# A change to a kernel

A Trainium2 kernel in raw Bass. Each change is traced through the code before it is run; then its result is given, and at the end why.

## The inputs

From the reference program:

~~~python
D_MODEL = 1024
BATCH = 1
SEQ = 256
DEPTH = 2
GRID_W = 64
CTX_LEN = 256
BLOCK = 128
WINDOW = 128
ROPE_THETA = 10000.0
A_HQ = 8
A_HKV = 2
A_HD = 64
B_H = 4
B_HD = 64
B_VD = 2 * B_HD
C_HQ = 8
C_HKV = 2
C_HD = 128
N_EXPERTS = 16
N_GROUPS = 4
EXPERTS_PER_GROUP = N_EXPERTS // N_GROUPS
TOP_K = 2
D_EXPERT = 512
N_EVEN = (DEPTH + 1) // 2
N_ODD = DEPTH // 2
ALPHA = (2 * DEPTH) ** 0.25
BETA = (8 * DEPTH) ** -0.25
LN_EPS = 1e-5
QK_EPS = 1e-6
SUBLN_EPS = 1e-5
EVEN_SPLITS = (A_HQ * A_HD, A_HKV * A_HD, A_HKV * A_HD, B_H * 2 * B_HD, B_H * 2 * B_HD, B_H * B_VD)
EVEN_IN = sum(EVEN_SPLITS)
EVEN_OUT = A_HQ * A_HD + B_H * B_VD
ODD_SPLITS = (C_HQ * C_HD, C_HKV * C_HD, C_HKV * C_HD)
ODD_IN = sum(ODD_SPLITS)
ODD_OUT = C_HQ * C_HD
DEPTH_2 = 4
N_MIXERS = 3
N_META = 16
NORM_EPS = 1e-6
FOX_HEADS = 16
FOX_HEAD_DIM = D_MODEL // FOX_HEADS
FOX_Q_BLOCK = 128
FOX_IN = 4 * D_MODEL + FOX_HEADS
GLA_HEADS = 4
GLA_DK = D_MODEL // 2 // GLA_HEADS
GLA_GATE_RANK = 16
def setup_inputs(seed=0):
    out = dict(first_inputs(seed))
    for name, value in second_inputs(seed + 1).items():
        if name != "x":
            out[name + "_2"] = value
    return out
def setup_inputs(seed=0):
    import zlib
    import numpy as np
    out = dict(_drawn_inputs(seed))
    spreads = {}
    factors = {'sink_logits': 8.0,
     'lam_k1': 8.0,
     'lam_q2': 5.041,
     'lam_k2': 6.836,
     'subln_g': 5.642,
     'q_norm_g': 8.0,
     'k_norm_g': 8.0,
     'fox_q_gain_2': 8.0,
     'fox_k_gain_2': 8.0,
     'gla_o_gain_2': 4.885,
     'gdn_o_gain_2': 7.314}
    for name, (base, spread) in spreads.items():
        noise = np.random.default_rng([zlib.crc32(name.encode()), seed]).standard_normal(out[name].shape)
        drawn = base * np.exp(spread * noise) if base else spread * noise
        out[name] = jnp.asarray(drawn.astype(out[name].dtype))
    for name, factor in factors.items():
        out[name] = (out[name] * factor).astype(out[name].dtype)
    return out
~~~

## The kernel

This version passes the check below. Parts that the changes do not touch are left out, as marked.

~~~python
from contextlib import ExitStack
import numpy as np
import concourse.bass as bass
from concourse import mybir
F32 = mybir.dt.float32
F32R = mybir.dt.float32r
U32 = mybir.dt.uint32
ACT = mybir.ActivationFunctionType
ALU = mybir.AluOpType
AX_X = mybir.AxisListType.X
P = 128
D = 1024
# ... lines 13 to 29 left out
TILES2 = [(0, META), (META, 128), (META + 128, 128)]
# ... lines 31 to 34 left out
WIDE = 256
LEVELS = 7
# ... lines 37 to 55 left out
    token = np.arange(P)[:, None, None] + P * np.arange(4)[None, :, None]
# ... lines 57 to 69 left out
        half, q = divmod(r, quarter)
# ... lines 71 to 103 left out
    def __init__(self, sem, numbers):
        self.sem, self.numbers, self.n = sem, numbers, 0
    def mark(self, *name):
        self.n += 1
        self.numbers[name] = self.n
        return 1
    def at(self, *name):
        return self.numbers.get(name, 1)
class Core:
    def __init__(self, nc, ctx, dram, values):
        self.nc, self.ctx, self.dram, self.values = nc, ctx, dram, values
        with ExitStack() as scope:
            self.ring = scope.enter_context(nc.sbuf_tensor("ring", [P, SLOTS, SLOT], F32))
# ... lines 117 to 132 left out
        with ExitStack() as scope:
            self.room = scope.enter_context(nc.sbuf_tensor("room", [P, self.room_size], F32))
# ... lines 135 to 155 left out
        self.rs_rows = self.stat[:].rearrange("p a t -> p (a t)")[:, 3 * T2:3 * T2 + 4]
        self.ps = ctx.enter_context(nc.psum_tensor("ps", [P, 8, 512], F32))
        self.ring_full = [self.sem(f"ring_full{j}") for j in range(SLOTS)]
        self.mm_done = self.sem("mm_done")
# ... lines 160 to 191 left out
    def count(self, name):
        if name not in self.counts:
            self.counts[name] = Count(self.sem(name), self.values.setdefault(name, {}))
        return self.counts[name]
# ... lines 196 to 198 left out
        at, n = SMALL_AT[name]
        return self.small[0:rows, at:at + n]
    def carve(self, sizes, reserve=0):
        at, out = 0, {}
# ... lines 203 to 219 left out
        at = view.offset - self.room[:].offset
# ... lines 221 to 250 left out
    def __init__(self, count, stage):
        self.count, self.stage = count, stage
    def mark(self, *name):
        return self.count.mark(self.stage, *name)
    def at(self, *name):
        return self.count.at(self.stage, *name)
class Stage:
    def __init__(self, core):
        self.c = core
        core.uid += 1
        kind = type(self).__name__
        self.pe, self.act, self.dve = (StageCount(core.count(f"{kind}_{e}"), core.uid) for e in ("tensor", "scalar", "vector"))
        self.tensor_done, self.scalar_done, self.vector_done = (x.count.sem for x in (self.pe, self.act, self.dve))
# ... lines 264 to 273 left out
    def pool(self, pool):
        pass
# ... lines 276 to 281 left out
    def __init__(self, core, first, n, at=None, banks=(4, 5, 7), turned=6):
        assert n % self.FOUR == 0
        self.c, self.first, self.n, self.banks, self.turned = core, first, n, banks, turned
        self.g0 = core.plan([1] * n)
        self.f0 = core.finished - n
        self.m0, self.b0 = first // self.FOUR, core.mod_batches
        core.mod_batches += 1
        if at is None:
            at = core.room_size - 2 * WIDE
        self.rows = core.room[:, at:at + 2 * WIDE].rearrange("p (j m) -> p j m", j=2)
        self.pick = core.room[:, at - 2 * self.FOUR:at]
# ... lines 293 to 350 left out
        ps = c.ps[:, self.turned, 0:4 * self.n].rearrange("p (c s) -> p c s", s=2)
# ... lines 352 to 355 left out
        for scale in (8, 32, 56, 80):
# ... lines 357 to 359 left out
                   .then_inc(done.count.sem, done.mark("scale"))
# ... lines 361 to 366 left out
    def __init__(self, core):
        super().__init__(core)
        self.slots = ModSlots(core, 0, 8, at=8)
# ... lines 370 to 389 left out
    def __init__(self, core, src, sources, items, parts, scaled):
        super().__init__(core)
        self.scaled = scaled
        self.src, self.sources, self.items = src, sources, items
        self.parts = parts
        self.t0 = min(it[4] for it in items)
        self.t1 = max(it[4] + it[5] for it in items)
        self.L0 = core.splits
        core.splits += 2 * len(sources)
        self.f0 = core.finished
        self.g0 = core.plan([sum(1 for it in items if it[0] == s) for s in range(len(sources))])
# ... lines 401 to 404 left out
        _, kind, lo, n, t0, tn, _ = self.items[i]
# ... lines 406 to 412 left out
        for i, (s, kind, lo, n, t0, tn, _) in enumerate(self.items):
# ... lines 414 to 457 left out
        dst, gain, factor = self.scaled
        dve.tensor_scalar(dst, gain, factor, None, ALU.mult).then_inc(self.vector_done, self.dve.mark("scaled"))
# ... lines 460 to 469 left out
def move_to(dst, scale=1.0):
# ... lines 471 to 474 left out
        return act.activation(dst, ps, ACT.Copy, scale=scale)
# ... lines 476 to 479 left out
def feature_items(dst, slots, t0, tn, scale=1.0, first=0):
# ... lines 481 to 485 left out
def token_items(dst, slots, tiles, lo=0, n=WIDE, at=0):
    out = []
    for j, s in enumerate(slots):
        for t, (t0, tn) in enumerate(tiles):
            out.append((s, "token", lo, n, t0, tn, move_to(dst[0:tn, t, at + j * WIDE:at + j * WIDE + n])))
    return out
class OddHeads(Stage):
    SIDE, SUMS, COLUMNS, TURNED = 4, 0, 1, 2
    def __init__(self, core, Q, K, sq_q, sq_k, gain, root, column, rs, tmp, mods):
        super().__init__(core)
        self.Q, self.K, self.sq_q, self.sq_k, self.gain, self.root, self.column, self.rs, self.tmp = Q, K, sq_q, sq_k, gain, root, column, rs, tmp
        self.mods = mods
        self.rotated = Q + [x[:, CTX:T1] for x in K]
        self.pooled = core.count("rotated")
        at = min(range(len(EPS)), key=lambda j: abs(EPS[j] / QK_EPS - 1.0))
        self.eps = core.s("eps")[:, at:at + 1]
    def tensor(self, pe):
# ... lines 503 to 514 left out
        for i, x in enumerate(self.rotated):
# ... lines 516 to 521 left out
            if i == 1:
                pe.wait_ge(self.vector_done, self.dve.at("root"))
                pe.wait_ge(self.scalar_done, self.act.at("rs"))
                for h in range(len(self.K)):
                    for q in range(self.SIDE):
                        one = c.s("ident")[:, 32 * q + h:32 * q + h + 1].to_broadcast([P, P])
# ... lines 528 to 571 left out
    def pool(self, pool):
        for i, x in enumerate(self.rotated):
            pool.wait_ge(self.tensor_done, self.pe.at("turned", i))
            pool.tensor_tensor(x, x, self.c.s("cos128"), ALU.mult).then_inc(self.pooled.sem, self.pooled.mark(i))
class HeadRoots(Stage):
    HEADS, SIDE = 4, 4
    def __init__(self, core, heads, gain, eps, sq, root, column, after, mods):
        super().__init__(core)
        self.heads, self.gain, self.sq, self.root, self.column, self.after, self.mods = heads, gain, sq, root, column, after, mods
        at = min(range(len(EPS)), key=lambda j: abs(EPS[j] * after * after / eps - 1.0))
        self.eps = core.s("eps")[:, at:at + 1]
    def tensor(self, pe):
# ... lines 584 to 594 left out
        for h in range(self.HEADS):
            for q in range(self.SIDE):
                one = c.s("ident")[:, 32 * q + h:32 * q + h + 1].to_broadcast([P, P])
# ... lines 598 to 623 left out
class Attention(Stage):
    def __init__(self, core, items, p, s, pT, cols, mods=None, single=0):
        super().__init__(core)
        self.items, self.p, self.sb, self.pT, self.cols = items, p, s, pT, cols
        self.M = max(len(it["maps"]) for it in items)
        self.depth, self.depth_of_banks = p.shape[1] // self.M, 4 // self.M
        self.mods, self.single, self.steps = mods, single, single - 4
        self.buffers = [(0, 1) if self.pair(i) else (i % 2,) for i in range(len(items))]
        self.sunk = core.count("sunk")
# ... lines 633 to 652 left out
        for half in range(2):
# ... lines 654 to 768 left out
    def vector(self, dve):
# ... lines 770 to 775 left out
        for step in range(self.steps_through(1)):
            if self.mods and step == self.steps + 2:
                self.mods.finish(dve, self.dve)
            if step < N:
                i, it = step, self.items[step]
                R, K = it["rows"], it["keys"]
# ... lines 782 to 798 left out
                        ins = dve.tensor_tensor(col[:, 2:3], col[:, 2:3], it["scale"], ALU.mult)
                    ins.then_inc(self.vector_done, self.dve.mark("max", i, m))
            for i in self.due(step, 1):
                it = self.items[i]
                R, K, M = it["rows"], it["keys"], len(it["maps"])
# ... lines 804 to 828 left out
    def scalar(self, act):
        c, N = self.c, len(self.items)
        for step in range(self.steps_through(3)):
            if step < N:
                i, it = step, self.items[step]
                R, K = it["rows"], it["keys"]
# ... lines 835 to 876 left out
class WindowAttention(Attention):
    def __init__(self, core, items, p, s, pT, cols, mods, single, wide, sinks):
        super().__init__(core, items, p, s, pT, cols, mods, single)
        self.wide, self.sinks = wide, sinks
# ... lines 881 to 886 left out
        for q, at in enumerate((384, 256)):
# ... lines 888 to 890 left out
    def pool(self, pool):
        pool.wait_ge(self.vector_done, self.dve.at("sinks"))
        for i in range(self.single):
            K = self.items[i]["keys"]
            for m in range(2):
                if self.earlier(i, m):
                    pool.wait_ge(self.scalar_done, self.act.at("exp", *self.earlier(i, m)))
                pool.tensor_copy(self.sb[:, self.home(i, m), K:K + 1], self.items[i]["sink"][m]).then_inc(self.sunk.sem, self.sunk.mark(i, m))
class CausalAttention(Attention):
    SECOND_ON_VECTOR = True
    def __init__(self, core, items, p, s, pT, cols, causal, quads):
        super().__init__(core, items, p, s, pT, cols)
        self.causal, self.quads = causal, quads
# ... lines 904 to 907 left out
        ins = dve.tensor_copy(self.causal[:, n:T2], c.s("causal"))
# ... lines 909 to 917 left out
    def __init__(self, core, layer, which, streams, nxt, shift_to=None, mods=None):
        super().__init__(core)
        self.prepare(layer, which, streams, nxt, shift_to)
        self.mods = mods
    def prepare(self, layer, which, streams, nxt, shift_to):
        c = self.c
        self.layer, self.which, self.streams, self.nxt, self.shift_to = layer, which, streams, nxt, shift_to
        self.t0, self.tn = streams[0][1], 256 * len(streams)
# ... lines 926 to 935 left out
        at = self.t0 if self.shift_to is None else self.shift_to
# ... lines 937 to 1056 left out
class Router(Stage):
    flows = True
    def __init__(self, core, behind, layer, t0, tn, m):
        super().__init__(core)
        self.behind, self.layer, self.t0, self.tn, self.nt, self.m = behind, layer, t0, tn, tn // P, m
        behind.next = self
        self.cleared = core.count("cleared")
# ... lines 1064 to 1066 left out
    def pool(self, pool):
        pool.wait_ge(self.behind.vector_done, self.behind.dve.at("normed", 0))
        pool.memset(self.c.slot_tokens, 0.0).then_inc(self.cleared.sem, self.cleared.mark(self.layer))
        pool.wait_ge(self.cleared.sem, self.cleared.at(self.layer))
    def tensor(self, pe):
        c, nt, ln = self.c, self.nt, self.behind
        at = SMALL_AT["w_router"][0]
# ... lines 1074 to 1203 left out
                dve.tensor_scalar(self.m["slots"][:, 2 * t + j, :], c.s("slots"), place[:, j, t:t + 1], None, ALU.is_equal)\
# ... lines 1205 to 1214 left out
class FeedForward(Stage):
    def __init__(self, core, t0, tn, groups, gate, up, down, gates=0):
        super().__init__(core)
        self.t0, self.tn, self.N = t0, tn, groups
        self.src = {"G": gate, "U": up, "D": down}
        self.gates = gates
        self.R = (groups - 2) // 2
# ... lines 1222 to 1251 left out
    def at(v, i, per_round):
        return v if i is None else v + i * per_round
    def load(self, sp, kind, n, i=None):
        c, g = self.c, self.g0 + self.pos(kind, n)
        offset = (lambda size: (n // 2) * size) if i is None else (lambda size: i * size + (n // 2) * size)
        if i is None:
            sem, count = c.release[g - SLOTS]
# ... lines 1259 to 1262 left out
        dst = c.ring[:, g % SLOTS, :].rearrange("p (k m) -> p k m", k=src.shape[1])
# ... lines 1264 to 1281 left out
        c, tn = self.c, self.tn
# ... lines 1283 to 1331 left out
    def scalar(self, act):
        c, tn = self.c, self.tn
# ... lines 1334 to 1342 left out
        def silu(n, i=None):
# ... lines 1344 to 1383 left out
        c, tn = self.c, self.tn
# ... lines 1385 to 1416 left out
        def add(n, js, i=None):
# ... lines 1418 to 1451 left out
class Experts(FeedForward):
# ... lines 1453 to 1547 left out
        at = self.at
# ... lines 1549 to 1570 left out
        def rows(e, half, i=None):
# ... lines 1572 to 1635 left out
    def gathered_scalar(self, act):
        c, N, nt, at = self.c, self.N, self.nt, self.at
# ... lines 1638 to 1647 left out
        def silu(n, i=None):
# ... lines 1649 to 1652 left out
        def xhi(e, half, i=None):
# ... lines 1654 to 1702 left out
        half = self.mods.n // 2
# ... lines 1704 to 1716 left out
        c, N, nt, at = self.c, self.N, self.nt, self.at
# ... lines 1718 to 1726 left out
        def xlo(e, half, i=None):
# ... lines 1728 to 1778 left out
class Move:
    def __init__(self, engine, fn, then=None):
        self.engine, self.fn, self.then = engine, fn, then
class Normed(Stage):
    ROOT_BANK = 4
    def normed(self, gain, T, parts, sq, ready):
        self.gain, self.T, self.tn, self.parts, self.sq, self.ready = gain, T, T.stop - T.start, parts, sq, ready
        self.rs = self.c.rs[:, 0:self.tn]
    def split_scalar(self, act):
        c = self.c
        for k in range(KC):
# ... lines 1790 to 1793 left out
            act.activation(self.sq[k], c.X[:, k, self.T], ACT.Square).then_inc(self.scalar_done, self.act.mark("sq", k))
# ... lines 1795 to 1800 left out
    def sums_tensor(self, pe):
        c = self.c
        for k in range(KC):
            g = k % 4
            pe.wait_ge(self.scalar_done, self.act.at("sq", k))
# ... lines 1806 to 1825 left out
class Stream:
    def stream(self, core, sources, items):
        self.sources, self.items = sources, items
# ... lines 1829 to 1843 left out
        for half in range(2):
# ... lines 1845 to 1849 left out
        for half in halves:
# ... lines 1851 to 1855 left out
        _, kind, lo, n, t0, tn, _ = self.items[i]
        rows, cols = (n, tn) if kind == "feature" else (tn, n)
        return self.c.ps[0:rows, i % 4, 0:cols]
    def moved(self, i):
        engine = self.items[i][6].engine
        return (self.vector_done, self.dve.at("moved", i)) if engine == "vector" else (self.scalar_done, self.act.at("moved", i))
    def product(self, pe, i, first_chunk):
        c = self.c
        s, kind, lo, n, t0, tn, _ = self.items[i]
# ... lines 1865 to 1876 left out
        mm.then_inc(c.mm_done, 1)
    def vacated(self, i):
# ... lines 1879 to 1884 stand in the diff
            self.buffer_free(act, i)
            act.wait_ge(self.c.mm_done, self.f0 + i + 1)
            move.fn(act, self.out(i)).then_inc(self.scalar_done, self.act.mark("moved", i))
        elif move.then:
            act.wait_ge(self.vector_done, self.dve.at("moved", i))
            move.then(act)
        s = self.items[i][0]
        if self.last_of[s] == i and s + SPLIT_SLOTS < len(self.sources):
            self.upper(act, s + SPLIT_SLOTS)
    def move_vector(self, dve, i):
        move = self.items[i][6]
# ... lines 1896 to 1901 stand in the diff
class OutNorm(Stream, LayerNorm):
    def __init__(self, core, src, parts, sources, layer, streams, nxt, attention=None):
        Stage.__init__(self, core)
        self.attention = attention
        if attention:
            attention.follow, self.flows = self, True
        self.prepare(layer, 0, streams, nxt, None)
        move = lambda k: lambda dve, ps: self.z(dve, k, ps)
        items = [(s, "feature", m * P, P, self.t0, self.tn, Move("vector", move(2 * s + m))) for s in range(4) for m in range(2)]
        self.stream(core, sources, items)
        self.src, self.parts = src, parts
    def summed(self, pe, k):
        pe.wait_ge(*self.moved(k))
# ... lines 1915 to 1954 left out
class NormProject(Stream, Normed):
    def __init__(self, core, gain, sources, items, sq, behind=None, zero=(), values=None):
        Stage.__init__(self, core)
        self.values = values
        self.stream(core, sources, items)
        self.normed(gain, slice(0, T2), core.x_parts, sq, behind and behind.added)
        self.behind, self.zero = behind, zero
        self.flows = behind is not None
        if behind:
            behind.next = self
        self.zeroed = core.count("zeroed")
# ... lines 1966 to 1986 left out
    def scalar(self, act):
# ... lines 1988 to 1992 left out
        for i in range(len(self.items)):
            self.move_scalar(act, i)
            if i == 3:
# ... lines 1996 to 2000 left out
                if self.zero:
                    act.wait_ge(self.zeroed.sem, self.zeroed.at(self.g0, len(self.zero) - 1))
# ... lines 2003 to 2026 left out
    def buffer_free(self, act, i):
        if self.is_value(i) and i >= self.values[0] + 4:
            odd = (i - self.values[0]) % 2
            act.wait_ge(self.tensor_done, self.pe.at("values", i - 4 - odd))
    def turn_values(self, pe, i):
        first, _, buffers = self.values
        for j in (i, i + 1):
            pe.wait_ge(*self.moved(j))
        for t, (t0, tn) in enumerate(TILES2):
# ... lines 2036 to 2038 left out
        tr.then_inc(self.tensor_done, self.pe.mark("values", i))
    def value_rows(self, act, i):
        first, rows, _ = self.values
        act.wait_ge(self.tensor_done, self.pe.at("values", i))
# ... lines 2043 to 2052 left out
    def pool(self, pool):
        if self.zero:
            pool.wait_ge(self.vector_done, self.dve.at("lo", KC - 1))
            for n, x in enumerate(self.zero):
                if n:
                    pool.wait_ge(self.zeroed.sem, self.zeroed.at(self.g0, n - 1))
                pool.memset(x, 0.0).then_inc(self.zeroed.sem, self.zeroed.mark(self.g0, n))
class FoxProject(NormProject):
# ... lines 2061 to 2063 left out
    def __init__(self, core, gain, sources, items, sq, behind, zero, m, heads, wf, bf):
        super().__init__(core, gain, sources, items, sq, behind, zero, (16, m["V"], m["OT"][:, 1:5, :]))
        self.m, self.heads, self.wf, self.bf = m, heads, wf, bf
        self.squares, self.roots = sq[0:4], sq[4:8]
        self.halves = core.room[:, self.HALVES:self.HALVES + 4 * P].rearrange("p (g r) -> p g r", g=4)
# ... lines 2069 to 2149 left out
    def beside_vector(self, dve, i):
# ... lines 2151 to 2176 left out
        if 7 <= i <= 22:
            n = i - 7
            x, gain, halves = self.heads[n][0:3]
# ... lines 2180 to 2190 left out
    def __init__(self, core, src, factor, sources, first, attention=None, spare=None):
# ... lines 2192 to 2196 left out
        items = [(s, "feature", m * P, P, first, T2 - first,
                  Move("vector", self.adder(2 * s + m, T))) for s in range(4) for m in range(2)]
# ... lines 2199 to 2248 left out
class SwiGlu(Normed):
# ... lines 2250 to 2254 left out
        room = core.room_part
        tn = T2 - first
        self.N, self.R = groups, (groups - 2) // 2
# ... lines 2258 to 2264 left out
        behind.next = self
# ... lines 2266 to 2296 left out
    def at(v, i, per_round):
        return v if i is None else v + i * per_round
    def load(self, sp, kind, n, i=None):
        c, g = self.c, self.g0 + self.pos(kind, n)
        offset = (lambda size: (n // 2) * size) if i is None else (lambda size: i * size + (n // 2) * size)
        if i is None:
            sem, count = c.release[g - SLOTS]
# ... lines 2304 to 2307 left out
        dst = c.ring[:, g % SLOTS, :].rearrange("p (k m) -> p k m", k=src.shape[1])
# ... lines 2309 to 2325 left out
        c, tn = self.c, self.tn
# ... lines 2327 to 2390 left out
        for half in range(2):
# ... lines 2392 to 2396 left out
    def scalar(self, act):
        c = self.c
        def silu(n, i=None):
# ... lines 2400 to 2421 left out
        for half in halves:
# ... lines 2423 to 2431 left out
        T, tn = self.T, self.tn
# ... lines 2433 to 2456 left out
        def add(n, js, i=None):
# ... lines 2458 to 2498 left out
class EvenProject(Stream, Stage):
    flows = True
    def __init__(self, core, behind, sources, items):
        super().__init__(core)
        self.behind = behind
        self.pooled = core.count("pooled")
        self.stream(core, sources, [it[:6] + (Move("scalar", it[6]),) for it in items])
        self.parts = [chunks_of(core.ACC_part), chunks_of(core.H_part)]
# ... lines 2507 to 2534 left out
        for st, t0 in ((0, 0), (1, CTX)):
# ... lines 2536 to 2538 left out
    def vector(self, dve):
# ... lines 2540 to 2559 left out
        for layer, w in enumerate((fox[:, 0], gla, gdn, fox[:, 1])):
            gain = c.s("norm_mix")[:, layer * KC:(layer + 1) * KC].unsqueeze(2).to_broadcast([P, KC, 16])
            dve.tensor_tensor(w, w, gain, ALU.mult)
    def pool(self, pool):
        c = self.c
        pool.wait_ge(self.behind.vector_done, self.behind.dve.at("scale"))
        pool.wait_ge(c.x_in, 16)
        for k in range(KC):
            if k not in self.ON_VECTOR:
                self.modulated(pool, k).then_inc(self.pooled.sem, self.pooled.mark(k))
class EvenHeads(Stage):
    def __init__(self, core, QK, KZ, KZB, lam, tmp, mods):
        super().__init__(core)
        self.QK, self.lam, self.tmp, self.mods = QK, lam, tmp, mods
        self.order = [4, 9, 10, 11, 12, 0, 1, 2, 3, 5, 6, 7, 8]
        self.copies = {4: [(KZ[o * 64:(o + 1) * 64, 2 * g + o, :], QK[g * 64:(g + 1) * 64, 4, :]) for g in range(2) for o in range(2)]}
        for h in range(4):
            self.copies[9 + h] = [(KZB[o * 64:(o + 1) * 64, 2 * h + o, :], QK[o * 64:(o + 1) * 64, 9 + h, :]) for o in range(2)]
        self.zero = []
        for x in (KZ, KZB):
            pairs = x.rearrange("p (a o) t -> p a o t", o=2)
            self.zero += [pairs[64:P, :, 0, :], pairs[0:64, :, 1, :]]
        self.zeroed = core.count("zeroed")
# ... lines 2583 to 2590 left out
    def scalar(self, act):
# ... lines 2592 to 2599 left out
        act.wait_ge(self.zeroed.sem, self.zeroed.at("even", len(self.zero) - 1))
# ... lines 2601 to 2626 left out
    def pool(self, pool):
        pool.wait_ge(self.c.stage_done, 3 * self.number)
        for n, x in enumerate(self.zero):
            if n:
                pool.wait_ge(self.zeroed.sem, self.zeroed.at("even", n - 1))
            pool.memset(x, 0.0).then_inc(self.zeroed.sem, self.zeroed.mark("even", n))
class Store(Stage):
    flows = True
    def __init__(self, core, behind):
        super().__init__(core)
        self.behind = behind
    def sync(self, sp):
        c = self.c
        for k in range(KC):
            self.behind.added(sp, k)
            sp.dma_start(c.dram["outT"][k * P:(k + 1) * P, :], c.X[:, k, META:T2]).then_inc(c.stored, 16)
# ... lines 2643 to 2653 stand in the diff
        return x[:, :, META:].rearrange("p h (n w) -> p h n w", w=2 << l)
    def halves(self, x, l):
        v, half = self.view(x, l), 1 << l
# ... lines 2657 to 2680 left out
    def beside_tensor(self, pe, i):
# ... lines 2682 to 2696 left out
        l = self.SCORES.get(i)
        if l is not None:
            if l < 0:
                pe.wait_ge(*self.moved(7))
                pe.wait_ge(self.scalar_done, self.act.at("z", 3))
            else:
                pe.wait_ge(self.vector_done, self.dve.at("scaled", l))
# ... lines 2704 to 2710 stand in the diff
                t0, tn = TILES2[t]
# ... lines 2712 to 2719 stand in the diff
                for h in range(4):
# ... lines 2721 to 2729 stand in the diff
                at = h * 256 + half * P
                bank = self.out_bank(u)
                pe.matmul(bank[:, 0:META], m["V"][0:META, 0, at:at + P], m["A0"][0:META, h, :], start=True, stop=True)
                for t in (1, 2):
                    t0, tn = TILES2[t]
# ... lines 2735 to 2749 stand in the diff
            mm.then_inc(self.tensor_done, self.pe.mark("spread"))
    def out_bank(self, u):
# ... lines 2752 to 2810 stand in the diff
            dve.wait_ge(self.tensor_done, self.pe.at("low rank"))
            dve.tensor_tensor(m["lr"], c.ps[:, self.LOW_RANK, 0:T2], self.rs, ALU.mult).then_inc(self.vector_done, self.dve.mark("low rank"))
        if i == 2:
            dve.memset(m["one"], 1.0).then_inc(self.vector_done, self.dve.mark("one"))
            dve.wait_ge(self.vector_done, self.dve.at("one"))
            for t0, _ in TILES2:
                ins = dve.memset(m["one"][:, :, t0:t0 + 1], 0.0)
            ins.then_inc(self.vector_done, self.dve.mark("starts"))
            levels = c.s("levels").rearrange("p (l t) -> p l t", l=LEVELS)
            for g in range(4):
                R = slice(32 * g, 32 * g + 32)
# ... lines 2822 to 2848 stand in the diff
            if l >= 2:
                dve.wait_ge(self.tensor_done, self.pe.at("pairs", l - 2))
            for x, y, e in zip(self.halves(m["M"][l % 2], l), (self.halves(m["K"], l)[0], self.halves(m["Q"], l)[1]),
                               self.halves(m["E"][l % 2], l)):
                ins = dve.tensor_tensor(x, y, e, ALU.mult)
            ins.then_inc(self.vector_done, self.dve.mark("scaled", l))
        l = self.SCORES.get(i - 1)
        if l is not None and l <= 4:
            dve.wait_ge(self.tensor_done, self.pe.at("pairs", l))
            if l < 0:
                dve.wait_ge(self.zeroed.sem, self.zeroed.at(self.g0, len(self.zero) - 1))
# ... lines 2860 to 2863 left out
            bank = c.ps[:, 4 + l % 2, :]
            ins = dve.copy_predicated(m["D"], mask.unsqueeze(1).to_broadcast([P, 8, 32]), bank[:, 0:256].rearrange("p (u t) -> p u t", u=8))
            if l <= 3:
# ... lines 2867 to 2885 stand in the diff
            dve.wait_ge(self.tensor_done, self.pe.at("kv", 1))
            for h in range(4):
                H = slice(256 * h, 256 * h + 256)
                ins = dve.scalar_tensor_tensor(m["S"][1][:, H], m["S"][0][:, H], m["ebl"][:, h:h + 1],
# ... lines 2890 to 2896 stand in the diff
            dve.wait_ge(self.scalar_done, self.act.at("silu", u))
            o = m["OT"][:, u, :]
            dve.scalar_tensor_tensor(o, o, c.s("gla_og")[:, u % 2:u % 2 + 1], m["R"][:, u, :], ALU.mult, ALU.mult)
class GdnProject(NormProject):
# ... lines 2901 to 2903 left out
    def __init__(self, core, gain, sources, items, sq, behind, zero, m):
# ... lines 2905 to 2920 left out
    def spread_in(self, act, dst, row, n, sem):
        rows = self.spread[row:row + n, :].rearrange("h t -> (h t)").unsqueeze(0).to_broadcast([P, n * T2])
        act.dma_start(dst, rows).then_inc(sem, 16)
# ... lines 2924 to 2963 left out
    def beside_scalar(self, act, i):
# ... lines 2965 to 2982 left out
        if i < 24:
            u = i
            if u >= 4:
                act.wait_ge(self.scalar_done, self.act.at("silu", u - 4))
            act.wait_ge(*self.moved(u))
            if u == 0:
                act.wait_ge(self.zeroed.sem, self.zeroed.at(self.g0, len(self.zero) - 1))
            act.activation(self.tmp[u % 4], self.chunk(u)[:, 0:T2], ACT.Copy, scale=self.tap(0, u))\
               .then_inc(self.scalar_done, self.act.mark("tap", u))
        if i % 2 == 1 and 3 <= i <= 25:
            for u in (i - 3, i - 2):
                act.wait_ge(self.vector_done, self.dve.at("tap", u, 3))
                x = self.chunk(u)[:, 3:3 + T2]
                act.activation(x, self.tmp[u % 4], ACT.Silu).then_inc(self.scalar_done, self.act.mark("silu", u))
            for u in (i - 3, i - 2):
                if u < 16:
                    act.wait_ge(self.scalar_done, self.act.at("silu", u))
# ... lines 3000 to 3094 left out
class GdnChunk(Stage):
    GROUPS = (range(0, 4), range(4, 8))
    def __init__(self, core, m, t):
        super().__init__(core)
        self.m, self.t = m, t
        self.t0, self.tn = TILES2[t]
        self.levels = (self.tn - 1).bit_length()
        self.last = t == 2
# ... lines 3103 to 3256 left out
    def scalar(self, act):
# ... lines 3258 to 3272 left out
        if self.last:
            act.activation(m["SQ"][:, :, 0:t0], m["OT"][:, :, 0:t0], ACT.Square).then_inc(self.scalar_done, self.act.mark("squares before"))
# ... lines 3275 to 3298 left out
def first_stack(c):
# ... lines 3300 to 3304 left out
    QK, KZ, V, OT = m["QK"], m["KZ"], m["V"], m["OT"]
# ... lines 3306 to 3321 left out
    for h in range(0, 8, 2):
        g = h // 4
        for t, (t0, tn) in enumerate(TILES1):
            keys = CTX if t < 2 else T1
            items.append(dict(
# ... lines 3327 to 3329 left out
                values=[(b * P, P, [V[:, b, g * P + 64 * o:g * P + 64 * o + 64] for o in range(2)]) for b in range(keys // P)],
                out=OT[:, h // 2, t0:t0 + tn]))
    for h in range(4):
        for t, (t0, tn) in enumerate(TILES1):
            keys = CTX if t < 2 else T1
            items.append(dict(
                rows=tn, keys=keys, lam=m["lam"][:, 3:4],
                maps=[[(QK[R, 5 + h, t0:t0 + tn], KZB[R, 2 * h + j, 0:keys])] for j, R in enumerate(halves)],
                values=[(b * P, P, V[:, b, 256 + h * P:256 + (h + 1) * P]) for b in range(keys // P)],
# ... lines 3339 to 3349 left out
    Q, K, V, OT = m["Q"], m["K"], m["V"], m["OT"]
# ... lines 3351 to 3359 left out
    items = [dict(rows=P, keys=T1, maps=[[(Q[:, h, t0:t0 + P], K[:, h // 4, :])]],
                  values=[(b * P, P, V[:, b, (h // 4) * P:(h // 4 + 1) * P]) for b in range(4)],
# ... lines 3362 to 3398 left out
def by_root(c, dst, t0, scale=None, then=None):
    rs = c.rs[:, t0:t0 + dst.shape[1]]
    if scale is None:
        return Move("vector", lambda dve, ps: dve.tensor_tensor(dst, ps, rs, ALU.mult), then)
    return Move("vector", lambda dve, ps: dve.scalar_tensor_tensor(dst, ps, scale, rs, ALU.mult, ALU.mult), then)
def normed_features(c, dst, slots, t0, tn, scale=None, then=None):
    out = []
    for j, s in enumerate(slots):
        for m in range(2):
# ... lines 3408 to 3421 stand in the diff
        for m in range(2):
            move = (lambda x: lambda act, ps: act.activation(x, ps, ACT.Copy))(dst[:, (2 * j + m) % 4, :])
            out.append((s, "feature", m * P, P, 0, T2, Move("scalar", move)))
    return out
def in_place(func):
    return lambda x: lambda act: act.activation(x, x, func)
def fox(c, j, layer, behind, first=0):
# ... lines 3429 to 3433 left out
    Q, K, V, OT = m["Q"], m["K"], m["V"], m["OT"]
    acc = c.ACC[:].rearrange("p k t -> p (k t)")
    KZ = [acc[:, h * T2:(h + 1) * T2] for h in range(15)] + [m["KZ15"]]
    w = d["fox_w_in"][j]
    pairs = acc[:, 0:14 * T2].rearrange("p (a t) -> p a t", a=7)
    sq = [c.room[:, 12528 + k * T2:12528 + (k + 1) * T2] for k in range(KC)]
# ... lines 3440 to 3452 left out
    for h in range(0, 16, 2):
        pair = slice((h // 2) * P, (h // 2 + 1) * P)
        for t, (t0, tn) in enumerate(TILES2):
# ... lines 3456 to 3458 left out
            items.append(dict(
# ... lines 3460 to 3464 left out
                values=[(TILES2[b][0], P, [V[:, b, h // 2 * P + 64 * o:h // 2 * P + 64 * o + 64] for o in range(2)]) for b in range(t + 1)],
# ... lines 3466 to 3478 left out
def gla(c, layer, behind):
    d = c.dram
    m = c.carve({"Q": (4, T2), "K": (4, T2), "V": (3, 1024), "R": (8, T2), "OT": (8, T2), "b": (4, T2), "e": (4, T2),
# ... lines 3482 to 3486 left out
    m["S"] = [acc[:, j * quarter:j * quarter + 1024] for j in range(2)]
    at = 2 * quarter
# ... lines 3489 to 3500 stand in the diff
def gdn(c, layer, behind):
    d = c.dram
    m = c.carve({"pre": (24, 3 + T2), "G": (8, T2), "OT": (8, T2), "BB": (8, T2), "KB": (8, T2),
                 "a": (3, 8), "w": (3, 8), "g": (3, 8), "b": (3, 8), "beta": (3, 8), "bT": (T2,),
                 "alog": (8,), "bl": (8,), "pick": (16,)}, reserve=6 * 1024)
    m["Q"], m["K"], m["V"] = (m["pre"][:, 8 * j:8 * j + 8, :] for j in range(3))
    m["QE"], m["EB"], m["KBE"] = m["OT"], c.ACC[:, :, 0:T2], c.H[:, :, 0:T2]
# ... lines 3508 to 3512 left out
    sq = [m["OT"][:, k, :] for k in range(KC)]
# ... lines 3514 to 3640 left out
~~~

## The check

Each version is built for the chip and then run in the instruction-level simulator with its race detector on. The run must end, and the outputs must be finite and agree with the reference within bounds. A version can fail by a data race, a semaphore race, a deadlock, NaN or inf, wrong values, a read of memory that it has not written, or a refusal by the build. The simulator fills memory that was never written with NaN and refuses most reads of bytes that still belong to an earlier tile.

## Change 1, to the kernel above

~~~diff
--- before.py
+++ after.py
@@ -1879,6 +1879,8 @@
         return self.moved(i)
     def buffer_free(self, act, i):
         pass
+    def before_lower(self, dve, i):
+        pass
     def move_scalar(self, act, i):
         move = self.items[i][6]
         if move.engine == "scalar":
@@ -1896,6 +1898,7 @@
         if move.engine == "vector":
             dve.wait_ge(self.c.mm_done, self.f0 + i + 1)
             move.fn(dve, self.out(i)).then_inc(self.vector_done, self.dve.mark("moved", i))
+        self.before_lower(dve, i)
         s = self.items[i][0]
         if self.last_of[s] == i and s + SPLIT_SLOTS < len(self.sources):
             self.lower(dve, s + SPLIT_SLOTS)
@@ -2643,11 +2646,12 @@
         sp.wait_ge(c.stored, 16 * KC)
 class GlaProject(NormProject):
     LOW_RANK, SUMS = 6, 0
-    SCORES = {9: -1, 11: 0, 12: 1, 14: 2, 15: 3, 16: 4, 17: 5, 19: 6}
-    GATED = {23: (0, 1), 24: (2, 3), 25: (4,), 26: (5,), 27: (6, 7)}
+    SCORES = {9: -1, 10: 0, 11: 1, 12: 2, 13: 3, 14: 4, 15: 5, 16: 6}
+    GATED = {20: (0, 1), 21: (2, 3), 22: (4, 5), 23: (6, 7)}
     def __init__(self, core, gain, sources, items, sq, behind, zero, m, squares):
-        super().__init__(core, gain, sources, items, sq, behind, zero)
+        super().__init__(core, gain, sources, items, sq, behind, zero, (8, m["V"], m["values"]))
         self.m, self.squares = m, squares
+        self.diffs = core.count("differences")
     def view(self, x, l):
         if l <= 3:
             return x.rearrange("p h t -> p (h t)").rearrange("p (n w) -> p n w", w=2 << l)
@@ -2704,7 +2708,7 @@
             if 1 <= l <= 4:
                 pe.wait_ge(self.vector_done, self.dve.at("kept", l - 2))
             self.pairs(pe, l)
-        if i == 19:
+        if i == 16:
             pe.wait_ge(self.vector_done, self.dve.at("kept", 4))
             pe.wait_ge(self.vector_done, self.dve.at("rest"))
             for t in range(2):
@@ -2712,8 +2716,8 @@
                 for h in range(4):
                     tr = pe.transpose(c.ps[0:tn, 4 + t, h * P:(h + 1) * P], m["KE"][:, h, t0:t0 + tn], c.s("ident"))
                 tr.then_inc(self.tensor_done, self.pe.mark("turned", t))
-        if i == 20:
-            pe.wait_ge(*self.moved(19))
+        if i == 17:
+            pe.wait_ge(self.scalar_done, self.act.at("values", 14, 0))
             for t in range(2):
                 tn = TILES2[t][1]
                 pe.wait_ge(self.scalar_done, self.act.at("turned", t))
@@ -2721,9 +2725,9 @@
                     mm = pe.matmul(c.ps[:, (6, 4)[t] + h // 2, 256 * (h % 2):256 * (h % 2) + 256], m["kT"][t][0:tn, h, :],
                                    m["V"][0:tn, t, h * 256:(h + 1) * 256], start=True, stop=True)
                 mm.then_inc(self.tensor_done, self.pe.mark("kv", t))
-        if 22 <= i < 26:
+        if 19 <= i < 23:
             pe.wait_ge(self.vector_done, self.dve.at("state", 1))
-            for u in (2 * (i - 22), 2 * (i - 22) + 1):
+            for u in (2 * (i - 19), 2 * (i - 19) + 1):
                 if u >= 4:
                     pe.wait_ge(self.scalar_done, self.act.at("square", u - 4))
                 h, half = divmod(u, 2)
@@ -2735,15 +2739,15 @@
                     pe.matmul(bank[:, t0:t0 + tn], m["V"][:, t, at:at + P], m["A"][:, 4 * (t - 1) + h, :], start=True, stop=False)
                     mm = pe.matmul(bank[:, t0:t0 + tn], m["S"][t - 1][:, at:at + P], m["QE"][:, h, t0:t0 + tn], start=False, stop=True)
                 mm.then_inc(self.tensor_done, self.pe.mark("o", u))
-        if i == 26:
-            pe.wait_ge(*self.moved(24))
+        if i == 22:
+            pe.wait_ge(*self.moved(20))
             for u in range(8):
                 h, half = divmod(u, 2)
                 pe.wait_ge(self.scalar_done, self.act.at("square", u))
                 mm = pe.matmul(c.ps[32 * h:32 * h + 32, self.SUMS, 0:T2], c.s("ones")[:, 0:32], self.squares[u],
                                start=(half == 0), stop=(half == 1))
             mm.then_inc(self.tensor_done, self.pe.mark("squares"))
-        if i == 27:
+        if i == 23:
             pe.wait_ge(self.vector_done, self.dve.at("head root"))
             for h in range(4):
                 mm = pe.matmul(self.spread(h), c.s("ident")[:, 32 * h:32 * h + 1].to_broadcast([P, P]), m["hr"], start=True, stop=True)
@@ -2752,59 +2756,78 @@
         return self.c.ps[:, 4 + (u + 2) % 4, :]
     def beside_scalar(self, act, i):
         c, m = self.c, self.m
-        for h in {3: (0, 1, 2), 5: (3,)}.get(i, ()):
+        for h in {3: (0, 1, 2), 4: (3,)}.get(i, ()):
             act.wait_ge(self.tensor_done, self.pe.at("z", h))
             act.activation(m["b"][:, h, :], c.ps[:, (7, 6, 4, 7)[h], 0:T2], ACT.Identity, bias=c.s("gla_ba")[:, h:h + 1])\
                .then_inc(self.scalar_done, self.act.mark("z", h))
-        if i == 6:
+        if i == 4:
             act.wait_ge(self.vector_done, self.dve.at("abs"))
             act.activation(m["e"], m["e"], ACT.Exp, scale=-1.0).then_inc(self.scalar_done, self.act.mark("e"))
             act.wait_ge(self.scalar_done, self.act.at("e"))
             act.activation(m["e"], m["e"], ACT.Ln, bias=1.0).then_inc(self.scalar_done, self.act.mark("ln"))
         l = self.SCORES.get(i + 3)
         if l is not None and l >= 0:
-            act.wait_ge(self.vector_done, self.dve.at("diff", l))
+            act.wait_ge(self.diffs.sem, self.diffs.at(l))
             for x, sign in zip(self.halves(m["E"][l % 2], l), (-1.0, 1.0)):
                 ins = act.activation(x, x, ACT.Exp, scale=sign / 16.0)
             ins.then_inc(self.scalar_done, self.act.mark("decay", l))
-        if i == 17:
+        if i == 15:
             act.wait_ge(self.vector_done, self.dve.at("left"))
             act.activation(m["KE"][:, :, 0:META + P], m["KE"][:, :, 0:META + P], ACT.Exp, scale=1.0 / 16.0)\
                .then_inc(self.scalar_done, self.act.mark("left"))
             act.activation(m["QE"][:, :, META:T2], m["b"][:, :, META:T2], ACT.Exp, scale=1.0 / 16.0)
             act.activation(m["ebl"], m["b"][:, :, META + P - 1], ACT.Exp, scale=1.0 / 16.0).then_inc(self.scalar_done, self.act.mark("gone"))
-        if i == 18:
+        if i == 16:
             act.wait_ge(self.vector_done, self.dve.at("kept", 4))
             for g in range(4):
                 R = slice(32 * g, 32 * g + 32)
                 ins = act.activation(m["A"][R, :, R], m["D"][R], ACT.Copy)
             ins.then_inc(self.scalar_done, self.act.mark("squares on the diagonal"))
-        if i == 19:
+        if i == 16:
             act.wait_ge(self.tensor_done, self.pe.at("pairs", 5))
             for r in (0, 64):
                 act.activation(m["A"][r:r + 32, :, r + 32:r + 64], c.ps[r:r + 32, 6, 0:256].rearrange("p (u t) -> p u t", u=8), ACT.Copy)
             act.wait_ge(self.tensor_done, self.pe.at("pairs", 6))
             act.activation(m["A"][0:64, :, 64:P], c.ps[0:64, 7, :].rearrange("p (u t) -> p u t", u=8), ACT.Copy)\
                .then_inc(self.scalar_done, self.act.mark("scores"))
-        if i >= 20:
+        if i >= 16:
             act.wait_ge(*self.moved(i))
-            x = m["R"][:, i - 20, :]
-            act.activation(x, x, ACT.Silu).then_inc(self.scalar_done, self.act.mark("silu", i - 20))
-        if i == 19:
+            x = m["R"][:, i - 16, :]
+            act.activation(x, x, ACT.Silu).then_inc(self.scalar_done, self.act.mark("silu", i - 16))
+        if i == 16:
             for t in range(2):
                 tn = TILES2[t][1]
                 act.wait_ge(self.tensor_done, self.pe.at("turned", t))
                 act.activation(m["kT"][t][0:tn], c.ps[0:tn, 4 + t, :].rearrange("p (h d) -> p h d", h=4), ACT.Copy)\
                    .then_inc(self.scalar_done, self.act.mark("turned", t))
-        if 22 <= i < 26:
-            for u in (2 * (i - 22), 2 * (i - 22) + 1):
+        if 19 <= i < 23:
+            for u in (2 * (i - 19), 2 * (i - 19) + 1):
                 act.wait_ge(self.tensor_done, self.pe.at("o", u))
                 act.activation(m["OT"][:, u, :], self.out_bank(u)[:, 0:T2], ACT.Copy).then_inc(self.scalar_done, self.act.mark("o", u))
                 act.activation(self.squares[u], self.out_bank(u)[:, 0:T2], ACT.Square).then_inc(self.scalar_done, self.act.mark("square", u))
-        if i == 26:
+        if i == 22:
             act.wait_ge(self.tensor_done, self.pe.at("squares"))
             act.activation(m["hr"], c.ps[:, self.SUMS, 0:T2], ACT.Sqrt, bias=c.s("eps")[:, 3:4], scale=1.0 / 256)\
                .then_inc(self.scalar_done, self.act.mark("head root"))
+    def before_lower(self, dve, i):
+        m = self.m
+        if i == 5:
+            dve.wait_ge(self.scalar_done, self.act.at("ln"))
+            dve.scalar_tensor_tensor(m["g"], m["b"], 0.0, m["e"], ALU.min, ALU.subtract).then_inc(self.vector_done, self.dve.mark("g"))
+            dve.wait_ge(self.vector_done, self.dve.at("g"))
+            dve.wait_ge(self.vector_done, self.dve.at("starts"))
+            b, one, g = (m[x].rearrange("p h t -> p (h t)") for x in ("b", "one", "g"))
+            dve.tensor_tensor_scan(b, one, g, 0.0, ALU.mult, ALU.add).then_inc(self.vector_done, self.dve.mark("b"))
+    def pool(self, pool):
+        super().pool(pool)
+        m = self.m
+        pool.wait_ge(self.vector_done, self.dve.at("b"))
+        for l in range(LEVELS):
+            b, e, half = self.view(m["b"], l), self.view(m["E"][l % 2], l), 1 << l
+            if l >= 2:
+                pool.wait_ge(self.vector_done, self.dve.at("scaled", l - 2))
+            start = b[:, :, half - 1:half] if l <= 3 else b[:, :, :, half - 1:half]
+            pool.tensor_tensor(e, b, start.to_broadcast(list(e.shape)), ALU.subtract).then_inc(self.diffs.sem, self.diffs.mark(l))
     def beside_vector(self, dve, i):
         c, m = self.c, self.m
         if i == 0:
@@ -2822,27 +2845,9 @@
                 dve.tensor_copy(m["masks"][R, 0, :], c.s("ident")[R, R])
                 ins = dve.tensor_copy(m["masks"][R, 1:6, :], levels[R, 0:5, R])
             ins.then_inc(self.vector_done, self.dve.mark("masks"))
-        if i == 5:
+        if i == 4:
             dve.wait_ge(self.scalar_done, self.act.at("z", 3))
             dve.scalar_tensor_tensor(m["e"], m["b"], -1.0, m["b"], ALU.mult, ALU.max).then_inc(self.vector_done, self.dve.mark("abs"))
-        if i == 7:
-            dve.wait_ge(self.scalar_done, self.act.at("ln"))
-            dve.scalar_tensor_tensor(m["g"], m["b"], 0.0, m["e"], ALU.min, ALU.subtract).then_inc(self.vector_done, self.dve.mark("g"))
-            dve.wait_ge(self.vector_done, self.dve.at("g"))
-            dve.wait_ge(self.vector_done, self.dve.at("starts"))
-            b, one, g = (m[x].rearrange("p h t -> p (h t)") for x in ("b", "one", "g"))
-            dve.tensor_tensor_scan(b, one, g, 0.0, ALU.mult, ALU.add).then_inc(self.vector_done, self.dve.mark("b"))
-            dve.wait_ge(self.vector_done, self.dve.at("b"))
-        l = self.SCORES.get(i + 3)
-        if l is not None and l >= 0:
-            b, e, half = self.view(m["b"], l), self.view(m["E"][l % 2], l), 1 << l
-            if l >= 2:
-                dve.wait_ge(self.vector_done, self.dve.at("scaled", l - 2))
-            if l <= 3:
-                ins = dve.tensor_tensor(e, b, b[:, :, half - 1:half].to_broadcast(list(e.shape)), ALU.subtract)
-            else:
-                ins = dve.tensor_tensor(e, b, b[:, :, :, half - 1:half].to_broadcast(list(e.shape)), ALU.subtract)
-            ins.then_inc(self.vector_done, self.dve.mark("diff", l))
         l = self.SCORES.get(i + 2)
         if l is not None and l >= 0:
             dve.wait_ge(self.scalar_done, self.act.at("decay", l))
@@ -2867,19 +2872,19 @@
                 ins = dve.copy_predicated(m["A0"][0:META], mask[0:META, 0:META].unsqueeze(1).to_broadcast([META, 4, META]),
                                           bank[0:META, 256:256 + 4 * META].rearrange("p (h t) -> p h t", h=4))
             ins.then_inc(self.vector_done, self.dve.mark("kept", l))
-        if i == 17:
+        if i == 15:
             for t in range(2):
                 t0, tn = TILES2[t]
                 b = m["b"][:, :, t0:t0 + tn]
                 ins = dve.tensor_tensor(m["KE"][:, :, t0:t0 + tn], b[:, :, tn - 1:tn].to_broadcast([P, 4, tn]), b, ALU.subtract)
             ins.then_inc(self.vector_done, self.dve.mark("left"))
-        if i == 18:
+        if i == 16:
             dve.wait_ge(self.scalar_done, self.act.at("gone"))
             T = slice(0, META + P)
             dve.tensor_tensor(m["KE"][:, :, T], m["KE"][:, :, T], m["K"][:, :, T], ALU.mult).then_inc(self.vector_done, self.dve.mark("rest"))
             T = slice(META, T2)
             dve.tensor_tensor(m["QE"][:, :, T], m["QE"][:, :, T], m["Q"][:, :, T], ALU.mult)
-        if i == 20:
+        if i == 17:
             dve.wait_ge(self.tensor_done, self.pe.at("kv", 0))
             dve.tensor_copy(m["S"][0].rearrange("p (a n) -> p a n", a=2), c.ps[:, 6:8, :]).then_inc(self.vector_done, self.dve.mark("state", 0))
             dve.wait_ge(self.vector_done, self.dve.at("state", 0))
@@ -2890,7 +2895,7 @@
                                                c.ps[:, 4 + h // 2, 256 * (h % 2):256 * (h % 2) + 256], ALU.mult, ALU.add)
             ins.then_inc(self.vector_done, self.dve.mark("state", 1))
         for u in self.GATED.get(i, ()):
-            if i == 27 and u == 6:
+            if i == 23 and u == 6:
                 dve.wait_ge(self.scalar_done, self.act.at("head root"))
                 dve.reciprocal(m["hr"], m["hr"]).then_inc(self.vector_done, self.dve.mark("head root"))
             dve.wait_ge(self.scalar_done, self.act.at("square", u))
@@ -3408,14 +3413,6 @@
             x = dst[:, 2 * j + m, t0:t0 + tn]
             out.append((s, "feature", m * P, P, t0, tn, by_root(c, x, t0, scale, then and then(x))))
     return out
-def normed_tokens(c, dst, slots):
-    out = []
-    for j, s in enumerate(slots):
-        for t, (t0, tn) in enumerate(TILES2):
-            move = (lambda x, t, tn: lambda act, ps: act.activation(x, ps, ACT.Copy, scale=c.rs_rows[0:tn, t:t + 1]))(
-                dst[0:tn, t, j * WIDE:(j + 1) * WIDE], t, tn)
-            out.append((s, "token", 0, WIDE, t0, tn, Move("scalar", move)))
-    return out
 def turned_features(dst, slots):
     out = []
     for j, s in enumerate(slots):
@@ -3489,12 +3486,13 @@
     m["A"] = acc[:, at:at + 1024].rearrange("p (u t) -> p u t", u=8)
     m["kT"] = [m["kT0"], acc[:, at + 1024:at + 1536].rearrange("p (h d) -> p h d", h=4)]
     m["masks"] = acc[:, at + 1536:at + 1728].rearrange("p (l t) -> p l t", l=6)
+    m["values"] = m["OT"][:, 1:5, :]
     m["E"], m["lr"], m["one"], m["hr"] = [m["e"], m["g"]], m["OT"][:, 0, :], m["OT"][:, 4:8, :], m["b"][:, 0, :]
     w = d["gla_w_in"]
     squares = [m[x].rearrange("p h t -> p (h t)")[:, k * T2:(k + 1) * T2] for x in ("e", "g") for k in range(4)]
     project = GlaProject(c, c.s("norm_mix")[:, layer * KC:(layer + 1) * KC], [columns(w, s * WIDE) for s in range(12)],
                          normed_features(c, m["Q"], [0, 1], 0, T2, scale=P ** -0.5) + normed_features(c, m["K"], [2, 3], 0, T2)
-                         + normed_tokens(c, m["V"], range(4, 8))
+                         + turned_features(m["values"], range(4, 8))
                          + normed_features(c, m["R"], range(8, 12), 0, T2), squares, behind, [m["A0"], m["D"], m["A"]], m, squares)
     yield project
     yield AddProject(c, m["OT"], [project.spread(k // 2) for k in range(KC)], [columns(d["gla_w_out"], s * WIDE) for s in range(4)], 0)
~~~

### Trace

1. The diff in order.
   - `Stream` gains a hook `before_lower`, which `move_vector` calls after the move.
   - `SCORES` becomes 9..16 and `GATED` becomes 20..23. `values=(8, V, OT[:,1:5])` and a semaphore `differences` are added.
   - PE steps 19, 20, 22..25, 26, 27 become 16, 17, 19..22, 22, 23. The kv step waits on scalar `("values", 14, 0)`.
   - Scalar steps shift likewise: z 3 and ln move to step 4, and decay waits on `diffs`.
   - `g` and the scan move to DVE `before_lower(5)`.
   - The seven differences move from DVE to a new Pool loop, and DVE's wait on `b` goes.
   - DVE steps shift: abs to 4, left to 15, rest to 16, state to 17.
   - `normed_tokens` goes, and V comes from `turned_features`.

2. Item numbers. Q is 0..3, K is 4..7, V is now 4 slots × 2 = 8..15, and R is 16..23, 24 in all. `i - 16` spans R 0..7. Item 20 is in bank 0, so `wait moved(20)` before the SUMS matmul into bank 0 is the right item. The numbering holds.

3. Does `OT[:,1:5]` collide with `one = OT[:,4:8]`? Buffer 3 is `OT[:,4]`, written by Scalar at item 11. The scan reads `one` in DVE step 5. Scalar step 7 waits `diffs.at(0)`, which Pool raises after `wait b`, so item 11 comes after the scan. `lr` is `OT[:,0]`, outside the buffers. The `o` writes to OT start at Scalar step 19, and the kv wait at PE 17 names pair 14. The bodies of `turn_values` and `value_rows` are left out in part. This collision closes.

4. Pool loop. l=0 writes e, whose last reader (`g`) precedes `b`. l=1 writes g, which the scan has read by `b`. l=2 writes e after `scaled 0`, and l=6 writes e after `scaled 4`. Operands are SBUF only, which GpSimd may access. Pool alone increments `differences`, 1..7, and Scalar waits 1..7. `hr = b[:,0]` is overwritten at Scalar step 22, after the `diffs` 6 wait and after `left`. The Pool side is ordered.

5. Is there a cycle?
   - Scalar 4 waits z 3 and then `abs` (DVE 4). DVE `before_lower(5)` waits `ln` (Scalar 4).
   - Scalar 9 waits diff 2, then `scaled 0` at DVE 8, then decay 0 at Scalar 7.
   - `scaled 2` at DVE 10 waits `pairs 0` at PE 10, which needs `scaled 0` at DVE 8.
   - PE 11 waits `kept -1` at DVE 10. PE 14 (l=4) waits `kept 2` at DVE 13.
   - PE 16 waits `kept 4` (DVE 15) and `rest` (DVE 16), which waits `gone` (Scalar 15).
   - PE 22 waits `square 7` (Scalar 22), which comes before Scalar's wait on `squares`.
   
   No cycle appears in the printed lines. The issue step of z 3 on PE is left out.

6. PSUM. Scores for l=-1..4 alternate banks 5 and 4, each guarded by `kept l-2`. l=5 is in bank 6 and l=6 in bank 7. Transposes into 4 and 5 follow `kept 4`. kv 0 into 6 and 7 follows the scalar `turned 0`, which sits behind the score copies on the Scalar queue. kv 1 follows `turned 1`. The banks are kept apart.

7. The removed DVE block. The old difference instructions sat on the DVE queue at steps 8 and up, and they also carried an order. Old `diff 0` was at DVE step 8, after `moved 6` and `moved 7`, on the same counter `vector_done`. Scalar waited `diff 0` before `decay 0`, and DVE waited `decay 0` before `scaled 0`. So K's last moves were complete before DVE read K.

8. Does the new chain still carry that? `scaled 0` now falls at DVE step 8 (`SCORES[10] = 0`). Its instruction is `tensor_tensor(x, y, e, ALU.mult)` with y from `self.halves(m["K"], 0)[0]`. For l=0 the view is the flattened `p h t`, so K[:,2] and K[:,3] are read. Those are written on DVE by `move.fn` for items 6 and 7. The only wait in front is `decay 0`, from Scalar step 7. That rests on `diffs 1`, then on Pool's `wait b`, and `b` is marked in `before_lower(5)`. This is after `moved 5` and before `moved 6` and `moved 7`. The chain therefore says nothing of items 6 and 7.

9. Could another wait cover item 7?
   - `if l >= 2` keeps the `pairs` wait out of l=0.
   - `move_scalar(7)` waits `moved` only when `move.then` is set. The K call gives no `then`.
   - PE's `wait moved(7)` is at step 9, and nothing from PE 9 returns to DVE before `scaled 0`.
   - A product that needs bank 3 vacated again is item 11, later still.
   - The call of `lower` at item 7 lies between. Its body is left out. It concerns weight splits, and a release by item 7's product precedes `moved 7`.
   
   The printed lines leave K's write and read on DVE with no semaphore between them.

10. Does queue order suffice? The Trainium skill's VectorE page says the DRAIN does not make a same-engine read after write safe without a semaphore, though on silicon one intervening op removed the stale read. The simulator's detector looks for an ordering, and this kernel waits on its own `vector_done` for such pairs (`g`, `starts`, `state 0`). The pair counts as unordered here even if `lower` puts instructions between.

11. Remaining reads. `left` at DVE 15 reads b, and an earlier decay wait covers it through `b`. `scaled 1` at step 9 has the same gap for items 6 and 7, since `decay 1` also rests on Pool and `b`. KE's `rest` reads K after `gone`, which follows `left`, so it is covered.

12. Weighing. The renumbering, the aliasing with `one`, the Pool buffers and the banks close. What stays open is DVE reading K[:,2:4] in `scaled 0` after its own moves 6 and 7, an order the removed differences had carried. It is present on every schedule and would be met first. The forecast is a data race on K in SBUF. The remaining doubt is what the unseen `lower` waits for.

Verdict before the run: it fails with a data race (chance of passing: 32 in 100).

### Result

The version failed with a data race.

~~~text
RaceCondition: Single-core race (core 0)
READ(room) without proper synchronization with prior op WRITE(room) which is DVE instruction #1933, but this READ is only synchronized with DVE instructions through #1930.
Prior Instruction I-27595 : DVE TensorTensor wait:S[mm_done]>=1050 out=[dt.float32@room_set+1632:[[22048, 128], [1, 272]]] in=[dt.float32@ps_set+1024:[[4096, 128], [1, 272]], dt.float32@stat_set+544:[[1024, 128], [1, 272]]] op=AluOpType.mult  update:S[GlaProject_vector]++1
Current Instruction I-27603 : DVE TensorTensor wait:S[GlaProject_scalar]>=26 out=[dt.float32@ACC_set:[[4096, 128], [2, 544]]] in=[dt.float32@room_set+1088:[[22048, 128], [2, 544]], dt.float32@room_set+10688:[[22048, 128], [2, 544]]] op=AluOpType.mult 
~~~

## Trying a fix

Steps 7 to 9 found this. The write at `room_set+1632` is item 6's move into K[:,2]; the read at `room_set+1088` is `scaled 0`, ordered only through #1930, before #1933. DVE needs a wait on `moved(7)` before `scaled 0`, which also mends `scaled 1`.

~~~diff
--- before.py
+++ after.py
@@ -2851,4 +2851,6 @@
         l = self.SCORES.get(i + 2)
         if l is not None and l >= 0:
+            if l == 0:
+                dve.wait_ge(*self.moved(7))
             dve.wait_ge(self.scalar_done, self.act.at("decay", l))
             if l >= 2:
~~~

Item 7 is moved at DVE step 7, before `scaled 0` at step 8, so the wait can be met and adds no cycle, count or space. It covers items 6 and 7, and all of K for the later levels. The earlier schedule may have carried other orders, and the left-out bodies of `turn_values`, `value_rows` and the `kept` block could still hide a second fault. A pass is more likely than not. Chance of passing: 77 in 100.

The patched version passed the check.

The run confirms that the wait on `moved(7)` clears the reported race and that no second fault stood behind it in the check; the patched version was not run on a chip. The patch cures the fault and keeps the differences on Pool. It gives up only the freedom of `scaled 0` to start before item 7's move completes. A Pool wait on `moved(7)` before difference 0 would also serve, but would hold back the differences.

## Why change 1 failed

The rule is that on VectorE same-engine queue order does not make a read after write safe. It comes from the Trainium skill's VectorE page, and the message shows that the check applies it.

That page measured stale reads between consecutive operations, but none with one intervening operation. Item 7's move lies between item 6's move and `scaled 0`. `scaled 0` also reads what item 7's move wrote, and whether `lower` puts an operation between those two is in lines left out. Harm on a chip is therefore unclear.

The trace in hindsight. The forecast of the trace was right. Steps 7 to 9 decided it, and they hold. One clause of step 6 is false: the printed wait on `kept l-2` is made only for l=1..4, so it does not guard the scores of l=-1 and l=0. The verdict did not rest on it.

The doubt in steps 9, 10 and 12 about the left-out body of `lower` is settled: nothing there made `scaled 0` wait for item 6. Step 11's further gap at `scaled 1` is closed in the patched version by the same wait, which stands earlier on the DVE queue. Step 5 left the issue step of z 3 unseen, and step 3 left `turn_values` and `value_rows` partly unseen; the check found no fault there in the patched version.

To carry over. When instructions move from one engine to another, list what their semaphore increment told later waiters about the old engine's earlier writes, and check that the new chain still covers each of those writes before its first read, even by the same engine.
